# A change to a kernel

A Trainium2 kernel in raw Bass. Each change is traced through the code before it is run; then its result is given, and at the end why.

## The inputs

From the reference program:

~~~python
D_MODEL = 1024
BATCH = 1
SEQ = 1024
DEPTH = 1
DEC_BATCH = 8
DEC_SEQ = 4
PAST_LEN = 1024
PAGE_SIZE = 128
HEAD_DIM = 64
MIX_W = D_MODEL
ATT_W = MIX_W // 2
SB_HEADS = ATT_W // HEAD_DIM
SB_BIAS_INIT = -7.0
CONV_CH = MIX_W - ATT_W
CONV_WIDTH = 31
IN_W = 3 * ATT_W + 2 * CONV_CH
Q_BLOCK = 128
N_EXPERTS = 16
N_EXPERT_GROUPS = 4
EXPERTS_PER_GROUP = N_EXPERTS // N_EXPERT_GROUPS
TOP_K = 2
D_EXPERT = D_MODEL // 2
EPS = 1e-6
kernel_name = 'hymba_stickbreak_conformer_moe_step'
_drawn_inputs = setup_inputs
def setup_inputs(seed: int = 0) -> dict:
    key = jax.random.key(seed)
    ks = jax.random.split(key, 32)
    f32 = jnp.float32
    n_pages = PAST_LEN // PAGE_SIZE
    n_used = DEC_BATCH * n_pages
    n_pool = n_used + n_used // 4
    nrm = lambda k, shape, s: jax.random.normal(k, shape, f32) * s
    page_table = jax.random.permutation(ks[5], n_pool)[:n_used].reshape(DEC_BATCH, n_pages).astype(jnp.int32)
    return {
        'x_prompt': nrm(ks[0], (BATCH, SEQ, D_MODEL), 1.0),
        'x_sample': nrm(ks[1], (DEC_BATCH, DEC_SEQ, D_MODEL), 1.0),
        'cache_k': nrm(ks[2], (DEPTH, n_pool, PAGE_SIZE, SB_HEADS, HEAD_DIM), 1.0),
        'cache_v': nrm(ks[3], (DEPTH, n_pool, PAGE_SIZE, SB_HEADS, HEAD_DIM), 1.0),
        'state_conv': nrm(ks[4], (DEPTH, DEC_BATCH, CONV_WIDTH - 1, CONV_CH), 0.5),
        'page_table': page_table,
        'c_prompt': nrm(ks[6], (BATCH, D_MODEL), 1.0),
        'c_sample': nrm(ks[7], (DEC_BATCH, D_MODEL), 1.0),
        'w_ada': nrm(ks[8], (DEPTH, D_MODEL, 6 * D_MODEL), 0.5 * D_MODEL ** -0.5),
        'b_ada': nrm(ks[9], (DEPTH, 6 * D_MODEL), 0.02),
        'norm_mix': 1.0 + nrm(ks[10], (DEPTH, D_MODEL), 0.05),
        'norm_ffn': 1.0 + nrm(ks[11], (DEPTH, D_MODEL), 0.05),
        'w_in': nrm(ks[12], (DEPTH, D_MODEL, IN_W), D_MODEL ** -0.5),
        'q_norm': 1.0 + nrm(ks[13], (DEPTH, HEAD_DIM), 0.05),
        'k_norm': 1.0 + nrm(ks[14], (DEPTH, HEAD_DIM), 0.05),
        'sb_bias': SB_BIAS_INIT + nrm(ks[25], (DEPTH, SB_HEADS), 0.1),
        'conv_w': nrm(ks[15], (DEPTH, CONV_WIDTH, CONV_CH), CONV_WIDTH ** -0.5),
        'conv_b': nrm(ks[16], (DEPTH, CONV_CH), 0.02),
        'conv_ln_g': 1.0 + nrm(ks[17], (DEPTH, CONV_CH), 0.05),
        'conv_ln_b': nrm(ks[18], (DEPTH, CONV_CH), 0.02),
        'w_out': nrm(ks[19], (DEPTH, MIX_W, D_MODEL), MIX_W ** -0.5),
        'w_router': nrm(ks[20], (D_MODEL, N_EXPERTS), D_MODEL ** -0.5),
        'b_router': nrm(ks[21], (N_EXPERTS,), 0.01),
        'w_gate': nrm(ks[22], (DEPTH, N_EXPERTS, D_MODEL, D_EXPERT), D_MODEL ** -0.5),
        'w_up': nrm(ks[23], (DEPTH, N_EXPERTS, D_MODEL, D_EXPERT), D_MODEL ** -0.5),
        'w_down': nrm(ks[24], (DEPTH, N_EXPERTS, D_EXPERT, D_MODEL), D_EXPERT ** -0.5),
    }
def setup_inputs(seed=0):
    import zlib
    import numpy as np
    out = dict(_drawn_inputs(seed))
    spreads = {}
    factors = {'cache_k': 7.533,
     'cache_v': 5.912,
     'q_norm': 8.0,
     'sb_bias': 6.979,
     'conv_b': 5.156,
     'conv_ln_g': 4.128,
     'conv_ln_b': 8.0}
    for name, (base, spread) in spreads.items():
        noise = np.random.default_rng([zlib.crc32(name.encode()), seed]).standard_normal(out[name].shape)
        drawn = base * np.exp(spread * noise) if base else spread * noise
        out[name] = jnp.asarray(drawn.astype(out[name].dtype))
    for name, factor in factors.items():
        out[name] = (out[name] * factor).astype(out[name].dtype)
    return out
~~~

## The kernel

This version passes the check below. Parts that the changes do not touch are left out, as marked.

~~~python
from contextlib import ExitStack
import concourse.bass as bass
from concourse import mybir
F32 = mybir.dt.float32
BF16 = mybir.dt.bfloat16
I32 = mybir.dt.int32
ALU = mybir.AluOpType
ACT = mybir.ActivationFunctionType
AX_X = mybir.AxisListType.X
P = 128
EPS = 1e-6
NEG = -1.0e30
# ... lines 13 to 15 left out
    def put(self, ins):
        self.n += 1
        ins.then_inc(self.sem, 1)
    def wait(self, back=0):
        if self.n - back > 0:
            self.eng.wait_ge(self.sem, self.n - back)
# ... lines 22 to 25 left out
def decoder_step(nc, x_prompt, x_sample, cache_k, cache_v, state_conv, page_table, c_prompt, c_sample,
# ... lines 27 to 31 left out
    DB, DS = x_sample.shape[:2]
    NS = DB * DS
    NPOOL, PAGE, H, HD = cache_k.shape[1:]
    NPG = page_table.shape[1]
    PAST = NPG * PAGE
    AW = H * HD
    CW, CC = conv_w.shape[1:]
# ... lines 39 to 46 left out
    NPAIR = H // 2
# ... lines 48 to 59 left out
    assert AW == 512 and CC == 512 and D == 1024 and PAGE == P and NS == 32 and F == 512
# ... lines 61 to 63 left out
    qT_d = nc.dram_tensor("qT_d", [NPAIR, P, SEQ], F32).ap()
    kT_d = nc.dram_tensor("kT_d", [NPAIR, P, SEQ], F32).ap()
# ... lines 66 to 79 left out
    with ctx:
        def sb(name, shape, dt=F32):
            return ctx.enter_context(nc.sbuf_tensor(name, shape, dt))
        def sem(name):
            return ctx.enter_context(nc.semaphore(name))
        big = sb("big", [P, 24576])
# ... lines 86 to 90 left out
        identf = sb("identf", [P, P])
        identb = sb("identb", [P, P], BF16)
        causal = sb("causal", [P, P], BF16)
        before = sb("before", [P, P], BF16)
        onesb = sb("onesb", [P, P], BF16)
        q_of_row = sb("q_of_row", [DS, H, DS], BF16)
# ... lines 97 to 104 left out
        pt = sb("pt", [1, DB * NPG], I32)
        st = sb("st", [P, 64])
        qTs = sb("qTs", [P, NPAIR, NS])
        kTs = sb("kTs", [P, NPAIR, NS])
# ... lines 109 to 132 left out
        bank = ctx.enter_context(nc.psum_tensor("bank", [P, 8, 512], F32))
# ... lines 134 to 137 left out
        w_in_sb = big[:, 0:A0].rearrange("p (k n) -> p k n", k=KD)
        c9 = big[0:1 + DB, A0:A0 + D]
        csig = big[0:1 + DB, A0 + D:A0 + 2 * D]
# ... lines 141 to 144 left out
        hrow = big[:, A0:A0 + 2 * D].rearrange("p (s n) -> p s n", s=2)
        hT = big[:, A0 + 2 * D:A0 + 4 * D].rearrange("p (s k n) -> p s k n", s=2, k=KD)
# ... lines 147 to 156 left out
        SX = TAIL + DS
        G0 = NCH * GX
        glu_s = low[:, G0:G0 + NCH * DB * SX].rearrange("p (c b n) -> p c b n", c=NCH, b=DB)
        B0 = G0 + NCH * DB * SX
# ... lines 161 to 164 left out
        ln_a = big[:, 15368:17416].rearrange("p (c n) -> p c n", c=NCH)
        ln_b = big[:, 12288:14336].rearrange("p (c n) -> p c n", c=NCH)
        ln_d = big[:, 14336:14848]
        ln_s = [big[:, 19464:19976], big[:, 14848:15360], big[:, 19976:19976 + NS]]
        stage = big[:, 0:6144].rearrange("p (s w n) -> p s w n", s=2, w=3)
        WIDE = (SEQ, SEQ // 2)
        SG0 = (6144, 6144 + 2 * WIDE[0])
        sig = [[big[:, SG0[w] + h * WIDE[w]:SG0[w] + (h + 1) * WIDE[w]] for h in range(2)] for w in range(2)]
        KP0 = (9216, 9216 + 2 * (WIDE[0] + 1))
        keep = [[big[:, KP0[w] + h * (WIDE[w] + 1):KP0[w] + (h + 1) * (WIDE[w] + 1)] for h in range(2)]
                for w in range(2)]
        AT0 = (12296, 12296 + 2 * WIDE[0])
        aT = [[big[:, AT0[w] + h * WIDE[w]:AT0[w] + (h + 1) * WIDE[w]] for h in range(2)] for w in range(2)]
        O0 = 24576 - NPAIR * TOK
        oT = big[:, O0:].rearrange("p (c n) -> p c n", c=NPAIR)
        KS = PAST // 4
        KN = KS + DS
        S0 = 17416
# ... lines 183 to 195 stand in the diff
        v_pg = low[:, B0:B0 + NPG * AW].rearrange("p (g n) -> p g n", g=NPG)
        w_out_sb = mid[:, :].rearrange("p (k n) -> p k n", k=KD)
        h2T = big[:, 17416:19464].rearrange("p (s k n) -> p s k n", s=2, k=KD)
        sqx = mods[:, :]
        lgT = big[:, 20008:20008 + 2 * P].rearrange("p (s n) -> p s n", s=2)
        lg_strip = bank[:, 6, 2 * P:4 * P].rearrange("p (s n) -> p s n", s=2)
        assert 20008 + 2 * P <= O0 and NT * E <= 2 * P
        x1 = low[:, 0:3 * D].rearrange("p (t n) -> p t n", t=3)
        h2 = [low[:, 3 * D:4 * D], low[:, B0 + 3 * D:B0 + 4 * D]]
        mod2 = low[:, B0:B0 + 3 * D].rearrange("p (w n) -> p w n", w=3)
        gffn = h2[1]
        mod2_s = low[:, G0:G0 + 3 * AC].rearrange("p (w n) -> p w n", w=3)
        gffn_s = low[:, G0 + 3 * AC:G0 + 4 * AC]
# ... lines 209 to 241 left out
        wts = big[:, :].rearrange("p (s n) -> p s n", s=2)
        wg_sb = wts[:, :, 0:4096].rearrange("p s (k n) -> p s k n", k=KD)
        wu_sb = wts[:, :, 4096:8192].rearrange("p s (k n) -> p s k n", k=KD)
        wd_sb = wts[:, :, 8192:12288].rearrange("p s (k n) -> p s k n", k=KF)
        xg = mid[:, 0:2048].rearrange("p (s n) -> p s n", s=2)
        xgT = mid[:, 2048:4096].rearrange("p (s k n) -> p s k n", s=2, k=KD)
        act_t = xt[:, :, 0:F]
        actT = mid[:, 5120:6144].rearrange("p (s k n) -> p s k n", s=2, k=KF)
        y_t = mid[:, 6144:8192].rearrange("p (s n) -> p s n", s=2)
        gate_row = low[:, 0:2 * D].rearrange("p (s n) -> p s n", s=2)
        xb = low[:, 2 * D:4 * D].rearrange("p (s n) -> p s n", s=2)
        phase = sem("phase")
        settled = sem("settled")
        names = ("c_in const_in pool_const c_sig c_silu cT_ps cT_sb st_ps st_sb ada_used rows_done late_used "
                 "late_rows mod1_in modT_ps modT_sb qkw_in "
# ... lines 257 to 263 stand in the diff
                 "v_in dve_c pool_c").split()
        S = {n: sem(n) for n in names}
        first = ("x_sq x_var x_rstd h_ready hT_ps hT_sb mm_chunk sg_done glu_done qk_sq qk_var qk_rstd qk_scaled "
                 "qk_done v_done post_ps glu_sb q_sb").split()
        third = ("ln_mean ln_cent ln_sq ln_var ln_dv ln_std ln_norm ln_sig ln_done mod2_in mix_mm x1_tmp x1_done "
# ... lines 269 to 275 stand in the diff
                   "lgT_ps": ("c_sig", 1), "lgT_sb": ("rows_done", 2)}
        S |= {n: S[m] for n, (m, _) in (routing | merging).items()}
        MM_ALL = NCHUNK * NTP + 1
        counted = {"hT_sb": 2 * NT, "mm_chunk": MM_ALL, "post_ps": 3 * NT}
        N0 = {n: counted.get(m, NT) for n, m in zip(third, first, strict=True)}
        N0 |= {n: n0 for n, (_, n0) in (routing | merging).items()}
        ada_in = [sem(f"ada_in{i}") for i in range(NEARLY)]
        late_in = [sem(f"late_in{i}") for i in range(NLBUF)]
        brow_in = [sem(f"brow_in{i}") for i in range(2)]
        rows_stored = [sem(f"rows_stored{i}") for i in range(2)]
        x_in = [sem(f"x_in{i}") for i in range(2)]
        kv_st = [sem(f"kv_st{i}") for i in range(2)]
        stage_in = [sem(f"stage_in{i}") for i in range(2)]
        k_in = ada_in
# ... lines 290 to 330 left out
        U = NPAIR * NTP
        CYCLES = U // 2
        assert NTP == 8 and NPG == 8 and DB == 8 and CYCLES == 2 * DB and KS == 2 * PAGE
# ... lines 334 to 357 left out
        def _(sp):
# ... lines 359 to 363 left out
            sp.dma_start(c9[1:1 + DB, :], c_sample).then_inc(S["c_in"], 16)
# ... lines 365 to 398 left out
            half_b = DB // 2
# ... lines 400 to 403 left out
            for j in range(4):
                const(bs[NS * j:NS * (j + 1), :], bass.AP(sb_bias.tensor, 0, [[1, H], [0, DS], [1, 1]]))
# ... lines 406 to 422 left out
            def store_tile(t):
                s = t % 2
                sp.wait_ge(S["qk_done"], t + 1)
                sp.dma_start(kp_out[t * P:(t + 1) * P, :], qk_t[:, s, AW:]).then_inc(kv_st[s], 16)
# ... lines 427 to 431 left out
                sp.dma_start(qT_d.rearrange("c p n -> p c n")[:, :, t * P:(t + 1) * P],
                             qT_t.rearrange("p (c n) -> p c n", c=NPAIR)).then_inc(S["qkT_st"], 16)
                sp.wait_ge(S["k_sb"], t + 1)
                sp.dma_start(kT_d.rearrange("c p n -> p c n")[:, :, t * P:(t + 1) * P],
                             kT_t.rearrange("p (c n) -> p c n", c=NPAIR)).then_inc(S["qkT_st"], 16)
            def store_sample():
# ... lines 438 to 442 left out
                for j in range(4):
                    sp.dma_start(bass.AP(new_conv_sample.tensor, (TAIL - DS) * CC + j * P,
                                         [[TAIL * CC, DB], [CC, DS], [1, P]]),
# ... lines 446 to 451 left out
            for t in range(NT):
# ... lines 453 to 462 left out
                if t == 2:
                    sp.dma_start(new_conv_sample[0, :, 0:TAIL - DS, :], state_conv[0, :, DS:TAIL, :])\
# ... lines 465 to 484 left out
            with sp.Fori(0, DB) as b:
                pages = []
                for g in range(NPG):
                    pages.append(sp.value_load(pt[0:1, bass.ds(b * NPG + g, 1)], min_val=0, max_val=NPOOL - 1))
                    sp.wait_ge(S["kt_ps"], 8 * b + g + 1)
                    sp.dma_start(k_pg[g], ck[bass.ds(pages[g], 1), :, :]
                                 .rearrange("a p n -> (a p) n")).then_inc(k_in[g], 16)
                sp.wait_ge(S["s_pv"], b + 1)
                for g in range(NPG):
                    sp.dma_start(v_pg[:, g, :], cv[bass.ds(pages[g], 1), :, :].rearrange("a p n -> (a p) n"))\
                        .then_inc(S["v_in"], 16)
                sp.dma_start(v_new, vs_out[bass.ds(b * DS, DS), :]).then_inc(S["v_in"], 16)
# ... lines 497 to 517 left out
            sp.wait_ge(S["s_mm"], DB)
            for k in range(KD):
                sp.dma_start(w_out_sb[:, k, :], w_out[0, k * P:(k + 1) * P, :])\
                    .then_inc(S[("w_attn_in", "w_conv_in")[k // NPAIR]], 16)
            load_x2(0)
            sp.wait_ge(S["s_pv"], DB + 1)
# ... lines 524 to 529 left out
            for w in range(3):
                base = ((2, 4, 3)[w] - 2) * NS * D
                for j in range(4):
                    sp.dma_start(mod2_s[NS * j:NS * (j + 1), w, :],
                                 bass.AP(mods_d.tensor, base + D + AC * j, [[D, DB], [0, DS], [1, AC]]))\
# ... lines 535 to 591 left out
        def _(pool):
            c = Chain(pool, S["pool_c"])
            c.put(pool.memset(identf[:, :], 0.0))
# ... lines 595 to 604 left out
            for m in (identf, identb):
                ins = pool.affine_select(out=m[:, :], in_=m[:, :], compare_op=ALU.not_equal, fill=1.0, base=0,
                                         pattern=[[-1, P]], channel_multiplier=1)
                if m is identf:
# ... lines 609 to 613 left out
            pool.affine_select(out=q_of_row[:, :, :], in_=q_of_row[:, :, :], compare_op=ALU.not_equal, fill=1.0,
                               base=0, pattern=[[0, H], [-1, DS]], channel_multiplier=1)
            for v, base, step in ((ramp_i[:, 0:NC], 0, 1), (ramp_i[:, NC:NC + EG], EG, -1),
                                  (ramp_i[:, NC + EG:NC + EG + E], E, -1),
                                  (ramp_i[:, NC + EG + E:NC + EG + E + NCAP], 0, UR),
                                  (ramp_i[:, NC + EG + E + NCAP:NC + EG + E + NCAP + NT], 1, 1),
                                  (ramp_i[:, NC + EG + E + NCAP + NT:], 1, 1)):
                pool.iota(v, pattern=[[step, v.shape[1]]], base=base, channel_multiplier=0)
            pool.wait_ge(S["pool_const"], 1)
            for j in range(4):
                c.wait()
                own = strip_sum[:, 0:NS]
                c.put(pool.tensor_copy(own, identf[:, 0:NS]) if j == 0 else
                      pool.tensor_tensor(own, own, identf[:, NS * j:NS * (j + 1)], ALU.add))
# ... lines 628 to 633 stand in the diff
            def rstd_x(t):
                pool.wait_ge(S["x_var"], t + 1)
                pool.tensor_tensor(st[:, 2 + t % 2:3 + t % 2], st[:, t % 2:t % 2 + 1], mhalf[:, 0:1], ALU.pow)\
                    .then_inc(S["x_rstd"], 1)
            rstd_x(0)
            rstd_x(1)
            for t in range(NT):
                pool.wait_ge(S["qk_var"], t + 1)
                pool.tensor_tensor(st[:, 32:48], st[:, 16:32], mhalf[:, :], ALU.pow).then_inc(S["qk_rstd"], 1)
                if t + 2 < NT:
                    rstd_x(t + 2)
                pool.wait_ge(S["qk_scaled"], t + 1)
                if t == 0:
                    pool.wait_ge(S["const_in"], 16 * N_CONST)
# ... lines 648 to 652 left out
            y_smp = cvT[:, :, SEQ:TOK].rearrange("p c (b n) -> p c b n", b=DB)
            t_smp = cv_tmp.rearrange("p (c b n) -> p c b n", c=NCH, b=DB)
            def per_channel(k):
                return cw[:, :, k:k + 1].unsqueeze(3).broadcast_to([P, NCH, DB, DS])
            c.put(pool.tensor_tensor(y_smp, glu_s[:, :, :, 0:DS], per_channel(0), ALU.mult))
            for tap in range(1, CW):
                c.put(pool.tensor_tensor(t_smp, glu_s[:, :, :, tap:tap + DS], per_channel(tap), ALU.mult))
# ... lines 660 to 750 left out
        def _(act):
# ... lines 752 to 755 left out
            nc.scalar.activation(cT[:, :, 0:1 + DB],
                                 bank[:, 0, 0:KD * 16].rearrange("p (k n) -> p k n", k=KD)[:, :, 0:1 + DB],
                                 ACT.Copy).then_inc(S["cT_sb"], 1)
# ... lines 759 to 765 left out
            def norm_x(t):
                act.wait_ge(S["x_rstd"], t + 1)
                act.wait_ge(S["x_sq"], t + 1)
                nc.scalar.activation(hrow[:, t % 2, :], xt[:, t % 2, :], ACT.Copy,
                                     scale=st[:, 2 + t % 2:3 + t % 2]).then_inc(S["h_ready"], 1)
            def evac_hT(t):
# ... lines 772 to 776 left out
                for k in range(KD):
                    jb = NS * (k // 2)
                    ins = nc.scalar.activation(hT[:, t % 2, k, :], flat[:, 2560 + k * P:2560 + (k + 1) * P],
                                               ACT.Identity, scale=modT[:, 1, k % 2, jb:jb + 1],
# ... lines 781 to 787 left out
            def evac_const():
                act.wait_ge(S["st_ps"], 1)
                nc.scalar.activation(cw[:, :, 0:CW + 3],
                                     bank[:, 1, 0:NCH * 64].rearrange("p (k n) -> p k n", k=NCH)[:, :, 0:CW + 3],
                                     ACT.Copy).then_inc(S["st_sb"], 1)
                for j in range(2):
                    for ch in range(NCH):
                        nc.scalar.activation(
                            glu_s[:, ch, 4 * j:4 * j + 4, 0:TAIL],
                            bank[:, (2, 7)[j], ch * 120:(ch + 1) * 120].rearrange("p (b n) -> p b n", b=4),
                            ACT.Copy).then_inc(S["st_sb"], 1)
                nc.scalar.activation(nbb[:, :], bb[:, :], ACT.Copy, scale=-1.0)
                nc.scalar.activation(nbs[:, :], bs[:, :], ACT.Copy, scale=-1.0)
            def evac_post(t):
                if t < NTP:
                    act.wait_ge(S["post_ps"], 3 * t + 1)
                    nc.scalar.activation(glu_x[:, :, TAIL + t * P:TAIL + (t + 1) * P],
                                         bank[:, 7, :].rearrange("p (k n) -> p k n", k=NCH), ACT.Copy)\
                        .then_inc(S["glu_sb"], 1)
                    for j, (dst, done) in enumerate(((qT_t, "q_sb"), (kT_t, "k_sb"))):
# ... lines 808 to 810 left out
                        nc.scalar.activation(dst, bank[:, 5 + j, :], ACT.Copy).then_inc(S[done], 1)
                else:
                    act.wait_ge(S["post_ps"], 3 * t + 3)
                    nc.scalar.activation(glu_s[:, :, :, TAIL:],
                                         bank[:, 7, 0:P].rearrange("p (c b n) -> p c b n", c=NCH, b=DB),
                                         ACT.Copy).then_inc(S["glu_sb"], 1)
                    for j, (dst, done) in enumerate(((qTs, "q_sb"), (kTs, "k_sb"))):
                        nc.scalar.activation(dst[:, :, :],
                                             bank[:, 5 + j, 0:P].rearrange("p (k n) -> p k n", k=NPAIR),
                                             ACT.Copy).then_inc(S[done], 1)
            evac_hT(0)
            for t in range(NTP):
# ... lines 823 to 842 left out
                nc.scalar.activation(v_t[:, s, :], bank[:, 4, :], ACT.Copy).then_inc(S["v_done"], 1)
# ... lines 844 to 852 left out
            nc.scalar.activation(v_t[:, s, 0:P], bank[:, 0, 2 * P:3 * P], ACT.Copy).then_inc(S["v_done"], 1)
# ... lines 854 to 856 left out
            act.wait_ge(S["qbd_done"], 1)
            stage_pair(act, 1)
            def sigmoids(i):
# ... lines 860 to 864 left out
                for h in range(2):
# ... lines 866 to 869 left out
                    nc.scalar.activation(keep[w][h][:, first:first + n], bank[:, 2 * (i % 2) + h, 0:n],
                                         ACT.Sigmoid, scale=-(HD ** -0.5),
                                         bias=nbb[:, 2 * pair + h:2 * pair + h + 1]).then_inc(S["keep_done"], 1)
                for h in range(2):
                    if u >= 2:
                        act.wait_ge(S["at_ps"], 2 * (i - 3) + h + 1)
                    nc.scalar.activation(sig[w][h][:, b0 * P:b1 * P], bank[:, 2 * (i % 2) + h, 0:n], ACT.Sigmoid,
                                         scale=HD ** -0.5, bias=bb[:, 2 * pair + h:2 * pair + h + 1])\
                        .then_inc(S["sig_done"], 1)
            def evac_aT(i):
# ... lines 880 to 882 left out
                for h in range(2):
                    act.wait_ge(S["at_ps"], 2 * i + h + 1)
                    nc.scalar.activation(aT[u % 2][h][:, b0 * P:b1 * P], bank[:, TURN_BANK["a", 2 * i + h], 0:(b1 - b0) * P],
                                         ACT.Copy).then_inc(S["at_sb"], 1)
            def evac_page(n):
                act.wait_ge(S["kt_ps"], 8 + n + 1)
                act.wait_ge(S["s_mm"], n // NPG)
                g = n % NPG
                nc.scalar.activation(kT[:, :, g * P:(g + 1) * P],
                                     bank[:, TURN_BANK["k", n], :].rearrange("p (c n) -> p c n", c=NPAIR),
                                     ACT.Copy).then_inc(S["kt_act"], 1)
            def sigmoids_s(b):
                act.wait_ge(S["s_mm"], b + 1)
                act.wait_ge(S["s_at"], b)
                act.wait_ge(S["s_a"], b)
                for dst, scale, bias, done in ((keep_s, -(HD ** -0.5), nbs, "s_keep"), (sig_s, HD ** -0.5, bs, "s_sig")):
                    nc.scalar.activation(dst[:, 0:KS], bank[:, 7, 0:KS], ACT.Sigmoid, scale=scale, bias=bias[:, :])\
                        .then_inc(S[done], 1)
                    nc.scalar.activation(dst[3 * NS:, KS:KS + DS], bank[3 * NS:, 7, KS:KS + DS], ACT.Sigmoid,
# ... lines 902 to 910 stand in the diff
                nc.scalar.activation(oT[:, pair, qb * P:(qb + 1) * P], bank[:, 6, 0:P], ACT.Copy).then_inc(S["o_sb"], 1)
            def ln_square(j):
                c0, n = LN_COLS[j]
                act.wait_ge(S["ln_cent"], N0["ln_cent"] + j + 1)
                if j >= 1:
                    act.wait_ge(S["ln_sum2"], N0["ln_sum2"] + j)
                nc.scalar.activation(ln_a[:, :, 0:n], cvT[:, :, c0:c0 + n], ACT.Square).then_inc(S["ln_sq"], 1)
            sigmoids(0)
            for c in range(CYCLES):
                if c in (5, 9):
                    act.wait_ge(S["pv_mm"], 2 * c - 2)
                    stage_pair(act, (c + 3) // 4)
                sigmoids(3 * c + 1)
# ... lines 924 to 946 left out
            def ln_gate(j):
# ... lines 948 to 951 left out
                for ch in range(NCH):
                    nc.scalar.activation(ln_b[:, ch, 0:n], cvT[:, ch, c0:c0 + n], ACT.Sigmoid,
                                         scale=cw[:, ch, CW + 1:CW + 2], bias=cw[:, ch, CW + 2:CW + 3])\
# ... lines 955 to 962 left out
            def strip_logits(t):
# ... lines 964 to 967 left out
                nc.scalar.activation(lgT[:, t % 2, 0:n], lg_strip[:, t % 2, 0:n], ACT.Copy).then_inc(S["lgT_sb"], 1)
            ln_gate(0)
            for t in range(NT):
# ... lines 971 to 977 left out
                if t < NTP:
                    for j in range(2):
                        nc.scalar.activation(h2T[:, t % 2, 4 * j:4 * j + 4, :],
                                             bank[:, 4 + j, :].rearrange("p (k n) -> p k n", k=4), ACT.Copy)\
                            .then_inc(S["h2T_sb"], 1)
                else:
                    nc.scalar.activation(h2T[:, t % 2, 0:2, :], bank[:, 4, 0:2 * P].rearrange("p (k n) -> p k n", k=2),
                                         ACT.Copy).then_inc(S["h2T_sb"], 2)
                for j, at in LN_AT.items():
                    if t == at:
                        ln_square(j)
                    if t == at + 1:
                        ln_gate(j)
                if t == LN_AT[2] + 1:
                    nc.scalar.activation(st[:, 60:61], mhalf[:, 0:1], ACT.Exp)
            strip_logits(NT - 1)
# ... lines 994 to 1000 stand in the diff
            nc.scalar.activation(at_row32, at_row, ACT.Copy).then_inc(S["row32_ready"], 1)
            def turned_lo(s):
                nc.scalar.activation(xgT[:, s, 0:4, :],
                                     bank[:, 4, :].rearrange("p (k n) -> p k n", k=4), ACT.Copy)\
                    .then_inc(S["xgT_sb"], 1)
            def gate_sigmoid(s):
                nc.scalar.activation(act_t[:, s, :], bank[:, 2 * s, :], ACT.Sigmoid).then_inc(S["g_sig"], 1)
            act.wait_ge(S["xg_ps"], 1)
            turned_lo(0)
            act.wait_ge(S["g_mm"], 1)
            gate_sigmoid(0)
            act.wait_ge(S["tiles_ready"], 2)
            pairs_used = act.value_load(n_pairs[0:1, 0:1], min_val=1, max_val=MP // 2 - 1)
            def turned_act(t, d):
                act.wait_ge(S["aT_ps"], t + 1)
                act.wait_ge(S["y_mm"], 2 * t + 2)
                nc.scalar.activation(actT[:, d, :, :], bank[:, 4, :].rearrange("p (k n) -> p k n", k=KF), ACT.Copy)\
# ... lines 1018 to 1030 left out
        def _(pe):
            pe.wait_ge(S["pool_const"], 1)
            pe.wait_ge(S["c_silu"], 1)
            for k in range(KD):
                mm = pe.transpose(bank[:, 0, k * 16:k * 16 + 1 + DB], c9[:, k * P:(k + 1) * P],
                                  identf[0:1 + DB, 0:1 + DB])
# ... lines 1037 to 1042 left out
            def turn_rows(w):
                pe.wait_ge(S["rows_done"], w + 1)
                for c in range(2):
                    mm = pe.transpose(bank[:, 7, (2 * w + c) * P:(2 * w + c + 1) * P],
                                      mrow[:, w, c * P:(c + 1) * P], identf[:, :])
# ... lines 1048 to 1061 left out
            def turn_h(t):
# ... lines 1063 to 1068 left out
                for k in range(KD):
                    mm = pe.transpose(bank[:, 5 + k // 4, (k % 4) * P:(k % 4 + 1) * P],
                                      hrow[:, t % 2, k * P:(k + 1) * P], identf[:, :])
                mm.then_inc(S["hT_ps"], 1)
            def turn_post(t):
# ... lines 1074 to 1077 left out
                for ch in range(NCH if t < NTP else 1):
                    mm = pe.transpose(bank[:, 7, ch * P:(ch + 1) * P], glu_t[:, s, ch * P:(ch + 1) * P], identf[:, :])
# ... lines 1080 to 1082 left out
                if t == NTP:
                    pe.wait_ge(S["q_sb"], NTP)
                    pe.wait_ge(S["k_sb"], NTP)
                    for j in range(2):
                        pe.transpose(bank[:, 5 + j, 0:P], qk_t[:, s, j * P:(j + 1) * P], identf[:, :])\
                            .then_inc(S["post_ps"], 1)
                    return
                for j in range(2):
                    for p in range(NPAIR):
                        mm = pe.transpose(bank[:, 5 + j, p * P:(p + 1) * P],
                                          qk_t[:, s, j * AW + p * P:j * AW + (p + 1) * P], identf[:, :])
# ... lines 1094 to 1110 left out
            def turn_const():
                pe.wait_ge(S["const_in"], 16 * N_CONST)
                for ch in range(NCH):
                    pe.transpose(bank[:, 1, ch * 64:ch * 64 + CW + 3], taps_in[0:CW + 3, ch * P:(ch + 1) * P],
                                 identf[0:CW + 3, 0:CW + 3])
                for j in range(2):
                    for ch in range(NCH):
                        mm = pe.transpose(bank[:, (2, 7)[j], ch * 120:(ch + 1) * 120],
                                          state_in[0:120, j, ch * P:(ch + 1) * P], identf[0:120, 0:120])
# ... lines 1120 to 1165 left out
            pe.sem_inc(S["kt_ps"], 8)
            pe.sem_inc(S["s_pv"], 1)
# ... lines 1168 to 1185 left out
            def turn_bank_free(item):
                at = ROUND.index(item)
                if at >= 2:
# ... lines 1189 to 1191 left out
                    elif kind == "k":
                        pe.wait_ge(S["kt_act"], n + 1)
                    else:
                        pe.wait_ge(S["ln_cent"], N0["ln_cent"] + 1)
            def turn_a(i):
                u, b0, b1 = SUB[i]
                for h in range(2):
                    pe.wait_ge(S["a_done"], 2 * i + h + 1)
                    turn_bank_free(("a", 2 * i + h))
                    for kb in range(b0, b1):
                        mm = pe.transpose(bank[:, TURN_BANK["a", 2 * i + h], (kb - b0) * P:(kb - b0 + 1) * P],
                                          sig[u % 2][h][:, kb * P:(kb + 1) * P], identf[:, :])
# ... lines 1204 to 1216 left out
            def turn_page(n):
                b, g = n // NPG, n % NPG
                pe.wait_ge(k_in[g], K0 + 16 * (b + 1))
                turn_bank_free(("k", n))
                for p in range(NPAIR):
                    mm = pe.transpose(bank[:, TURN_BANK["k", n], p * P:(p + 1) * P], k_pg[g][:, p * P:(p + 1) * P],
                                      identf[:, :])
                mm.then_inc(S["kt_ps"], 1)
            def scores_s(b):
                pe.wait_ge(S["kt_act"], NPG * (b + 1))
                if b == 0:
                    pe.wait_ge(S["qbd_done"], 1)
                else:
                    pe.wait_ge(S["s_o"], 2 * b)
                for p in range(NPAIR):
                    for j in range(4):
                        pe.matmul(bank[NS * j:NS * (j + 1), 7, 0:KS], q_bd[:, b, p, :], kT[:, p, j * KS:(j + 1) * KS],
                                  start=(p == 0), stop=(p == NPAIR - 1))
                for p in range(NPAIR):
                    pe.matmul(bank[3 * NS:, 7, KS:KS + DS], q_bd[:, b, p, :], kTs[:, p, b * DS:(b + 1) * DS],
                              start=(p == 0), stop=False)
                pe.matmul(bank[3 * NS:, 7, KS:KS + DS], q_of_row[:, :, :].rearrange("p h i -> p (h i)"),
                          causal[0:DS, 0:DS], start=False, stop=True).then_inc(S["s_mm"], 1)
            def turn_a_s(b):
                pe.wait_ge(S["s_a"], b + 1)
                for i in range(2):
                    pe.transpose(bank[:, 7, i * P:(i + 1) * P], sig_s[:, i * P:(i + 1) * P], identf[:, :])
                pe.transpose(bank[0:DS, 7, 2 * P:3 * P], sig_s[:, KS:KS + DS], identf[:, :]).then_inc(S["s_at"], 1)
# ... lines 1245 to 1262 stand in the diff
                if j >= 1:
                    pe.wait_ge(S["ln_norm"], N0["ln_norm"] + j)
                pe.matmul(bank[:, out_bank, 0:n], mean_of[:, :], ln_s[j][:, 0:n], start=True, stop=True)\
                    .then_inc(S["ln_mean"], 1)
            scores(0)
            for c in range(CYCLES):
                u, b = 2 * c, c // 2
                scores(3 * c + 1)
                if c >= 1:
                    turn_a(3 * c - 1)
                    values(u - 2)
                if c % 2 == 1:
                    turn_a_s(b)
# ... lines 1276 to 1297 left out
            strips_to_o(DB - 1)
            values(U - 1)
            MIX_AT = {t: max(u for u in range(U) if unit(u)[1] == t) + 1 for t in range(NTP)}
            def mix(t, part, halves=(0, 1)):
                if part == 0:
# ... lines 1303 to 1305 left out
                    if t == 0:
                        pe.wait_ge(S["sig_done"], 2 * len(SUB))
                        pe.wait_ge(S["w_attn_in"], 16 * NPAIR)
                else:
                    pe.wait_ge(S["ln_done"], N0["ln_done"] + t // 4 + 1)
                    if t == 0:
                        pe.wait_ge(S["w_conv_in"], 16 * NPAIR)
                cat = oT if part == 0 else cvT
                for cc in halves:
                    for k in range(part * NPAIR, (part + 1) * NPAIR):
                        mm = pe.matmul(bank[:, 2 * (t % 2) + cc, :], cat[:, k % NPAIR, t * P:(t + 1) * P],
# ... lines 1317 to 1319 left out
            def mix_sample():
                pe.wait_ge(S["x1_tmp"], N0["x1_tmp"] + NTP - 1)
                pe.wait_ge(S["s_o"], 2 * DB)
                pe.wait_ge(S["ln_done"], N0["ln_done"] + 3)
                for k in range(KD):
                    cat = oT if k < NPAIR else cvT
                    for j in range(4):
                        mm = pe.matmul(bank[NS * j:NS * (j + 1), 0, 0:AC], cat[:, k % NPAIR, SEQ:TOK],
                                       w_out_sb[:, k, AC * j:AC * (j + 1)], start=(k == 0), stop=(k == KD - 1))
                mm.then_inc(S["mix_mm"], 1)
            def row_sum():
                pe.wait_ge(S["x2_sq"], N0["x2_sq"] + NT)
                pe.matmul(bank[:, 1, 0:1], strip_sum[:, :], st[:, 5:6], start=True, stop=True).then_inc(S["row_sum"], 1)
            def ln_var(j):
                pe.wait_ge(S["ln_sum2"], N0["ln_sum2"] + j + 1)
                if j == 0:
                    pe.wait_ge(S["s_o"], 2 * DB)
# ... lines 1337 to 1344 left out
            def route(t):
# ... lines 1346 to 1348 left out
                for k in range(KD if t < NTP else 2):
                    mm = pe.transpose(bank[:, 4 + k // 4, (k % 4) * P:(k % 4 + 1) * P], h2[t % 2][:, k * P:(k + 1) * P],
                                      identf[:, :])
# ... lines 1352 to 1362 left out
            def router_sum(t):
                n = P if t < NTP else NS
                pe.wait_ge(S["lgT_sb"], N0["lgT_sb"] + t + 1)
                pe.matmul(bank[0:n, 6, t * E:(t + 1) * E], lgT[:, t % 2, 0:n], strip_sum[:, 0:E], start=True, stop=True)\
# ... lines 1367 to 1413 left out
            pe.wait_ge(S["hot_ready"], N0["hot_ready"] + 1)
            pe.wait_ge(S["part_ready"], N0["part_ready"] + 1)
            to_slots(bank[:, 2, 0:2 * MT].rearrange("p (w n) -> p w n", w=2), at_row, lambda a: tile_id[:, a, 0:2, :])
            pe.wait_ge(S["hot_ready"], N0["hot_ready"] + 2)
            pe.wait_ge(S["row32_ready"], N0["row32_ready"] + 1)
            to_slots(bank[:, 3, 0:MT].unsqueeze(1), at_row32, lambda a: tile_w[:, a, :].unsqueeze(1))
            def turn_x(s):
                for k in range(KD):
                    mm = pe.transpose(bank[:, 4 + k // 4, (k % 4) * P:(k % 4 + 1) * P],
                                      xg[:, s, k * P:(k + 1) * P], identf[:, :])
# ... lines 1424 to 1433 left out
            def turn_act(s):
                for k in range(KF):
                    mm = pe.transpose(bank[:, 4, k * P:(k + 1) * P], act_t[:, s, k * P:(k + 1) * P], identf[:, :])
# ... lines 1437 to 1490 left out
        def _(dve):
# ... lines 1492 to 1503 left out
            def sample_hT():
# ... lines 1505 to 1507 left out
                per_seq = [modT[:, w, :, :].rearrange("p c (j b) -> p c j b", j=4)[:, :, :, 1:1 + DB] for w in range(2)]
                for cb in range(2):
                    src = flat[:, 2560:2560 + D].rearrange("p (j c b n) -> p j c b n", j=4, c=2, n=DS)[:, :, cb, 0:DB, :]
                    dst = hT[:, t % 2, :, :].rearrange("p (j c) (b n) -> p j c b n", c=2, n=DS)[:, :, cb, 0:DB, :]
                    c.put(V.tensor_tensor(dst, src, per_seq[1][:, cb].unsqueeze(3).broadcast_to([P, 4, DB, DS]),
                                          ALU.mult))
                    c.wait()
                    V.tensor_tensor(dst, dst, per_seq[0][:, cb].unsqueeze(3).broadcast_to([P, 4, DB, DS]),
# ... lines 1516 to 1627 left out
            c.put(V.memset(keep_s[:, KS:], 1.0))
            c.put(V.memset(sig_s[:, KS:], 0.0))
            c.put(V.memset(left[3 * NS:, :], 1.0))
            c.wait()
            for h in range(H):
                pp = slice(64 * (h % 2), 64 * (h % 2) + 64)
                c.put(V.tensor_copy(q_bd[pp, :, h // 2, h * DS:(h + 1) * DS],
                                    qTs[pp, h // 2, :].rearrange("p (b n) -> p b n", b=DB)))
            c.wait()
            dve.sem_inc(S["qbd_done"], 1)
# ... lines 1638 to 1647 left out
                    kept = keep[w][h][:, first + b0 * P:end][:, ::-1]
                    V.tensor_tensor_scan(kept, kept, kept, 1.0, ALU.mult, ALU.bypass).then_inc(S["scan_done"], 1)
            def weigh(i):
                u, b0, b1 = SUB[i]
                K, w = keys(u), u % 2
                first = WIDE[w] - K + 1
                for h in range(2):
                    dve.wait_ge(S["sig_done"], 2 * i + h + 1)
                    dve.wait_ge(S["scan_done"], 2 * i + h + 1)
                    V.tensor_tensor(sig[w][h][:, b0 * P:b1 * P], sig[w][h][:, b0 * P:b1 * P],
                                    keep[w][h][:, first + b0 * P:first + b1 * P], ALU.mult).then_inc(S["a_done"], 1)
            def stick_s(b):
                dve.wait_ge(S["s_keep"], 2 * b + 2)
# ... lines 1661 to 1676 stand in the diff
                V.tensor_copy(aT_s[:, 0:2 * P], bank[:, 7, 0:2 * P]).then_inc(S["s_at_sb"], 1)
                V.tensor_copy(aT_s[0:DS, 2 * P:3 * P], bank[0:DS, 7, 2 * P:3 * P]).then_inc(S["s_at_sb"], 1)
            def evac_o_s(b):
                dve.wait_ge(S["s_o_ps"], b + 1)
                own = bank[:, 7, 0:NPAIR * 2 * DS].rearrange("p (c n) -> p c n", c=NPAIR)
                for hh in range(2):
                    pp = slice(64 * hh, 64 * hh + 64)
                    V.tensor_copy(oT[pp, :, SEQ + b * DS:SEQ + (b + 1) * DS], own[pp, :, DS * hh:DS * hh + DS])\
                        .then_inc(S["s_o"], 1)
            def conv_tap(tap):
                n0 = SEQ - 2 * P
                for ch in range(NCH):
                    out, x = cvT[:, ch, n0:SEQ], glu_x[:, ch, n0 + tap:SEQ + tap]
# ... lines 1690 to 1725 left out
            evac_o_s(DB - 1)
# ... lines 1727 to 1743 left out
            def ln_diag(j):
                dve.wait_ge(S["ln_std"], N0["ln_std"] + j + 1)
                for i, (c0, n) in enumerate(LN_BLOCKS[j]):
                    V.tensor_scalar(ln_d[0:n, c0:c0 + n], identf[0:n, 0:n], st[0:n, 20 + i:21 + i], float(CC),
# ... lines 1748 to 1916 left out
                m = min(n, MB)
                exps = r_te[:, 0:2 * n].rearrange("p (x t) -> p x t", x=2)
                held = held[:, :].rearrange("p (t x) -> p t x", x=2)
                for x, m in ((0, n), (1, min(n, MB))):
                    c.put(V.tensor_reduce(exps[:, x, 0:m], ends[:, x, 0:m], AX_X, ALU.add))
                c.wait()
                for x, m in ((0, n), (1, min(n, MB))):
                    c.put(V.tensor_scalar(exps[:, x, 0:m], exps[:, x, 0:m], E - 1.0, None, ALU.min))
                c.wait()
                for x, m in ((0, n), (1, min(n, MB))):
                    c.put(V.tensor_copy(held[:, 0:m, x], exps[:, x, 0:m]))
                c.wait()
            experts_of(NFIRST, first_exp)
# ... lines 1930 to 1936 stand in the diff
                               ALU.is_equal))
            dve.sem_inc(S["hot_ready"], 1)
            op(V.tensor_tensor(r_hs, r_hot, r_e.rearrange("p t e -> p (t e)").unsqueeze(1).broadcast_to([P, 2, NT * E]),
                               ALU.mult))
            op(V.tensor_reduce(wgt[:, :, :].rearrange("p j t -> p (j t)"), r_hs.rearrange("p j (t e) -> p (j t) e", e=E),
                               AX_X, ALU.add))
            op(V.tensor_tensor(r_a, wgt[:, 0, :], wgt[:, 1, :], ALU.add))
            op(V.reciprocal(r_b, r_a))
            op(V.tensor_tensor(r_w.rearrange("p (j t) -> p j t", j=2), wgt[:, :, :], r_b.unsqueeze(1).broadcast_to([P, 2, NT]),
                               ALU.mult))
            dve.wait_ge(S["slots_done"], N0["slots_done"] + 1)
            for half, n in ((slice(0, UR), MT), (slice(UR, P), MB)):
                c.put(V.tensor_copy(r_tok[half, 0:n], bank[half, 2, 0:n]))
# ... lines 1950 to 1958 left out
            dve.sem_inc(S["hot_ready"], 1)
# ... lines 1960 to 1969 left out
            op(V.tensor_scalar(idx[:, :, 3], idx[:, :, 2], DS.bit_length() - 1, None, ALU.arith_shift_right))
# ... lines 1971 to 2053 left out
~~~

## The check

Each version is built for the chip and then run in the instruction-level simulator with its race detector on. The run must end, and the outputs must be finite and agree with the reference within bounds. A version can fail by a data race, a semaphore race, a deadlock, NaN or inf, wrong values, a read of memory that it has not written, or a refusal by the build. The simulator fills memory that was never written with NaN and refuses most reads of bytes that still belong to an earlier tile.

## Change 1, to the kernel above

~~~diff
--- before.py
+++ after.py
@@ -183,13 +183,14 @@
         keep_s = big[:, S0:S0 + KN + 1]
         sig_s = big[:, S0 + 264:S0 + 264 + KN]
         aT_s = big[:, S0 + 528:S0 + 528 + 3 * P]
-        o_all = big[:, S0 + 912:S0 + 912 + AW]
+        o_all = big[:, S0 + 912:S0 + 912 + P]
         left = big[:, S0 + 1552:S0 + 1553]
         cv_tmp = big[:, S0 + 1560:S0 + 1560 + P]
         assert S0 + 1560 + P <= O0
         v_new = xt[0:DS, 1, 0:AW]
         q_bd = xt[:, 0, :].rearrange("p (b c n) -> p b c n", b=DB, c=NPAIR)
         strip_sum = sb("strip_sum", [P, P])
+        own_rows = sb("own_rows", [P, NS])
         kT = mid[:, 0:NPAIR * PAST].rearrange("p (c n) -> p c n", c=NPAIR)
         k_pg = [v[:, n0 + g * AW:n0 + (g + 1) * AW]
                 for v, n0 in ((big, 15368), (mid, NPAIR * PAST)) for g in range(NPG // 2)]
@@ -257,7 +258,7 @@
                  "x_sq x_var x_rstd h_ready hT_ps hT_sb mm_chunk sg_done glu_done qk_sq qk_var qk_rstd qk_scaled "
                  "qk_done v_done post_ps glu_sb q_sb k_sb qkT_st conv_st "
                  "qk_mm keep_done sig_done scan_done a_done at_ps at_sb pv_mm o_sb w_attn_in w_conv_in "
-                 "kt_ps kt_act qbd_done s_mm s_keep s_sig s_left s_scan s_a s_at s_at_sb s_pv s_o_all s_o_ps s_o "
+                 "kt_ps kt_act qbd_done s_mm s_keep s_sig eq_ready s_scan s_a s_at s_at_sb s_pv s_o_all s_o_ps s_o "
                  "h2T_sb lg_mm "
                  "tok_ready col_ready exp_ready tiles_ready "
                  "xg_ps xgT_sb xgT_hi g_mm u_mm g_sig g_act act_done aT_ps aT_sb y_mm y_done x1_st "
@@ -269,7 +270,7 @@
                  "x2_sq x2_var x2_rstd h2_done h2_ps").split()
         S |= {n: S[m] for n, m in zip(third, first, strict=True)}
         routing = {"z_ready": ("s_scan", DB), "mask_ready": ("s_a", DB), "rank_ready": ("s_at", DB),
-                   "eq_ready": ("s_left", DB), "part_ready": ("s_keep", 2 * DB), "hot_ready": ("s_at_sb", 2 * DB),
+                   "part_ready": ("s_keep", 2 * DB), "hot_ready": ("s_at_sb", 2 * DB),
                    "row32_ready": ("s_o_all", DB), "slots_done": ("s_o_ps", DB)}
         merging = {"ln_sum": ("c_silu", 1), "ln_sum2": ("cT_ps", 1), "ln_diag": ("cT_sb", 1), "ln_bc": ("st_ps", 1),
                    "conv_done": ("modT_ps", 2), "row_sum": ("modT_sb", 2), "first_in": ("c_in", 32),
@@ -628,6 +629,9 @@
             c.wait()
             for j in range(1, 4):
                 c.put(pool.tensor_copy(strip_sum[:, NS * j:NS * (j + 1)], strip_sum[:, 0:NS]))
+            for p in range(NPAIR):
+                r0 = NS * p + 2 * DS * p
+                c.put(pool.tensor_copy(own_rows[:, 2 * DS * p:2 * DS * (p + 1)], identf[:, r0:r0 + 2 * DS]))
             c.wait()
             pool.iota(part_i[:, :], pattern=[[0, 1]], base=0, channel_multiplier=1).then_inc(S["pool_const"], 1)
             pool.wait_ge(S["pool_const"], 2)
@@ -902,9 +906,8 @@
                                          scale=scale, bias=bias[3 * NS:, :]).then_inc(S[done], 1)
             def evac_o_all(b):
                 act.wait_ge(S["s_pv"], b + 2)
-                act.wait_ge(S["s_left"], b + 1)
                 act.wait_ge(S["s_o_ps"], b)
-                nc.scalar.activation(o_all, bank[:, 7, :], ACT.Copy, scale=left).then_inc(S["s_o_all"], 1)
+                nc.scalar.activation(o_all, bank[:, 7, 0:P], ACT.Copy).then_inc(S["s_o_all"], 1)
             def evac_o(u):
                 pair, qb = unit(u)
                 act.wait_ge(S["pv_mm"], u + 1)
@@ -994,7 +997,7 @@
             join(act, 2)
             act.wait_ge(S["z_ready"], N0["z_ready"] + 1)
             nc.scalar.activation(r_e, r_z, ACT.Exp).then_inc(S["exp_ready"], 1)
-            act.wait_ge(S["eq_ready"], N0["eq_ready"] + 1)
+            act.wait_ge(S["eq_ready"], 1)
             nc.scalar.activation(tile_id[:, :, 0, :], tile_id[:, :, 2, :], ACT.Copy, scale=part[:, 0:1])\
                 .then_inc(S["part_ready"], 1)
             act.wait_ge(S["hot_ready"], N0["hot_ready"] + 1)
@@ -1245,18 +1248,18 @@
             def values_s(b):
                 pe.wait_ge(S["v_in"], 16 * (NPG + 1) * (b + 1))
                 pe.wait_ge(S["s_at_sb"], 2 * (b + 1))
-                for i in range(2):
-                    for j in range(4):
-                        mm = pe.matmul(bank[NS * j:NS * (j + 1), 7, :], aT_s[:, i * P + NS * j:i * P + NS * (j + 1)],
-                                       v_pg[:, 2 * j + i, :], start=(i == 0), stop=(i == 1 and j < 3))
-                pe.matmul(bank[3 * NS:, 7, :], aT_s[0:DS, 2 * P + 3 * NS:3 * P], v_new, start=False, stop=True)\
-                    .then_inc(S["s_pv"], 1)
+                for g in range(NPG):
+                    i, j = g % 2, g // 2
+                    for p in range(NPAIR):
+                        pe.matmul(bank[NS * p:NS * (p + 1), 7, 0:P], aT_s[:, i * P + NS * j:i * P + NS * (j + 1)],
+                                  v_pg[:, g, p * P:(p + 1) * P], start=(g == 0), stop=False)
+                for p in range(NPAIR):
+                    mm = pe.matmul(bank[NS * p:NS * (p + 1), 7, 0:P], aT_s[0:DS, 2 * P + 3 * NS:3 * P],
+                                   v_new[:, p * P:(p + 1) * P], start=False, stop=True)
+                mm.then_inc(S["s_pv"], 1)
             def strips_to_o(b):
                 pe.wait_ge(S["s_o_all"], b + 1)
-                for p in range(NPAIR):
-                    mm = pe.matmul(bank[:, 7, p * 2 * DS:(p + 1) * 2 * DS], o_all[:, p * P:(p + 1) * P],
-                                   strip_sum[:, p * 2 * DS:(p + 1) * 2 * DS], start=True, stop=True)
-                mm.then_inc(S["s_o_ps"], 1)
+                pe.matmul(bank[:, 7, 0:NS], o_all, own_rows[:, :], start=True, stop=True).then_inc(S["s_o_ps"], 1)
             def ln_mean(j, out_bank):
                 n = LN_COLS[j][1]
                 pe.wait_ge(S["ln_sum"], N0["ln_sum"] + LN_SUMMED[j])
@@ -1661,16 +1664,15 @@
                 kept = keep_s[:, 0:KN][:, ::-1]
                 V.tensor_tensor_scan(kept, kept, kept, 1.0, ALU.mult, ALU.bypass).then_inc(S["s_scan"], 1)
                 dve.wait_ge(S["s_scan"], b + 1)
-                dve.wait_ge(S["s_o_all"], b)
                 strip = [slice(NS * j, NS * (j + 1)) for j in range(4)]
                 c.put(V.tensor_copy(left[strip[2], :], keep_s[strip[3], 0:1]))
-                dve.wait_ge(S["s_sig"], 2 * b + 2)
-                V.tensor_tensor(sig_s, sig_s, keep_s[:, 1:KN + 1], ALU.mult).then_inc(S["s_a"], 1)
                 c.wait()
                 c.put(V.tensor_tensor(left[strip[1], :], left[strip[2], :], keep_s[strip[2], 0:1], ALU.mult))
                 c.wait()
-                V.tensor_tensor(left[strip[0], :], left[strip[1], :], keep_s[strip[1], 0:1], ALU.mult)\
-                    .then_inc(S["s_left"], 1)
+                c.put(V.tensor_tensor(left[strip[0], :], left[strip[1], :], keep_s[strip[1], 0:1], ALU.mult))
+                c.wait()
+                dve.wait_ge(S["s_sig"], 2 * b + 2)
+                V.scalar_tensor_tensor(sig_s, sig_s, left, keep_s[:, 1:KN + 1], ALU.mult, ALU.mult).then_inc(S["s_a"], 1)
             def evac_a_s(b):
                 dve.wait_ge(S["s_at"], b + 1)
                 dve.wait_ge(S["s_pv"], b + 1)
@@ -1930,7 +1932,7 @@
             dve.sem_inc(S["tiles_ready"], 1)
             V.tensor_tensor(tile_id[:, :, 2, :], row(unit_no, 2 * NT, NC), r_unit.unsqueeze(2).broadcast_to([P, 2 * NT, NC]),
                             ALU.is_equal).then_inc(S["eq_ready"], 1)
-            dve.wait_ge(S["eq_ready"], N0["eq_ready"] + 1)
+            dve.wait_ge(S["eq_ready"], 1)
             c.put(V.tensor_tensor(tile_id[:, :, 1, :], tile_id[:, :, 2, :],
                                   tile_1.unsqueeze(2).broadcast_to([P, 2 * NT, NC]), ALU.mult))
             op(V.tensor_tensor(at_row, row(unit_no[:, 0:UR], 2 * NT, UR), r_row.unsqueeze(2).broadcast_to([P, 2 * NT, UR]),
~~~

### Trace

**Step 1. Hunks in order.**
- `o_all` shrinks from AW = 512 to P = 128 columns of `big` at S0 + 912 = 18328. A new SBUF tensor `own_rows` [P, NS] is added, 128 bytes per partition.
- `names`: `s_left` gives its place to a semaphore of its own, `eq_ready`.
- `routing`: the alias of `eq_ready` onto `s_left` goes, and with it `N0["eq_ready"]`.
- Pool: four copies from `identf` fill `own_rows` through the `pool_c` chain.
- ACT `evac_o_all`: the `s_left` wait and `scale=left` go. It reads bank 7 columns 0:128.
- ACT: the later `eq_ready` wait becomes 1.
- PE `values_s`: pair p now goes to quadrant p of bank 7, columns 0:128. `strips_to_o` becomes one matmul with `own_rows`.
- DVE `stick_s`: the `s_o_all` wait and the `s_left` increment go. `left` is applied in a `scalar_tensor_tensor` that increments `s_a`.
- DVE: the later `eq_ready` wait becomes 1.

**Step 2. `own_rows`: values and order.** p = 0 gives r0 = 0, columns 0:8 from `identf` columns 0:8. p = 1 gives r0 = 40, columns 8:16 from 40:48. p = 3 gives r0 = 96 + 24 = 120, columns 24:32 from 120:128, in bounds. All 32 columns are written. Thus `own_rows[k, 8p + q]` is 1 exactly at k = 40p + q.

Is `identf` finished when it is read? `pool.wait_ge(S["pool_const"], 1)` and then `c.wait()` in the j loop stand before. The lines that attach that increment are left out, but the j = 0 copy reads the same tensor at the same point. Each core of Pool copies its own partitions, so there is no cross-core read.

Does PE see the writes? The copies use `c.put`; the `c.wait()` after them covers all of them; the iota then increments `pool_const`, and Pool waits for 2 before `rstd_x(0)`. `x_rstd` gates ACT's `norm_x`, which increments `h_ready`; the normalised rows feed `turn_h`, whose wait lines are left out. A further printed path: `qk_rstd` and `x_rstd` from Pool both precede the prompt's q and k. By `o_all`, PE also depends on ACT instructions issued after `norm_x`'s wait on `x_rstd`: `pe.wait_ge(S["s_o_all"], b + 1)`. That closes the order.

**Step 3. `left`, run by hand.** After `s_scan` reaches b + 1, `keep_s[:, 0:1]` holds each strip's whole product. `left[64:96]` takes strip 3's product, `c.wait()`, `left[32:64]` takes left[64:96] times strip 2's, `c.wait()`, `left[0:32]` takes left[32:64] times strip 1's, then the added `c.wait()`. `left[96:128]` is 1.0 from the memset. Every partition is written before `scalar_tensor_tensor` reads it.

The Trainium skill's VectorE page warns that a per-partition scalar written by the preceding instruction is read stale without a semaphore. Here the third product is in `c.put` and the following `c.wait()` waits for it, so the warning is met.

Operands: `sig_s` is 260 columns, `keep_s[:, 1:261]` is 260, `left` is [128, 1], all SBUF fp32 starting at partition 0. The cross-quadrant hang of that page needs two tensor inputs in different quadrants; the two small products have both inputs in strip 2, then both in strip 1. Legal.

Columns 256:260 of strips 0 to 2: sig is 0.0 and keep 1.0 by memset; 0 × left × 1 stays 0, and the scan of ones stays 1. Finite.

**Step 4. The removed waits of `stick_s` and `evac_o_all`.** `s_o_all >= b` guarded `left` against ACT's scaled copy of the previous trip. ACT no longer reads it. The last remaining reader is DVE's own instruction of trip b - 1. Does trip b's write of `left` follow it? `stick_s(b)` waits `s_keep >= 2b + 2`; `sigmoids_s(b)` produces that after `act.wait_ge(S["s_a"], b)`, the completion of that reader. For b = 0 nothing precedes.

The overwrite of `keep_s` by `sigmoids_s(b)` is covered by the same wait, since the reads of column 0 are complete before the instruction carrying `s_a` issues; that of `sig_s`, which PE also reads in `turn_a_s`, is covered by the same wait together with `act.wait_ge(S["s_at"], b)`. `dve.wait_ge(S["s_sig"], 2 * b + 2)` now stands later but still before `sig_s` is touched. No new cycle: `s_sig` needs `s_mm`, `s_at` and `s_a` of earlier trips only, and the chain waits are for earlier DVE work.

**Step 5. `values_s`.** b = 0: `v_in` ≥ 144, `s_at_sb` ≥ 2. g = 0: i = 0, j = 0; g = 5: i = 1, j = 2; g = 7: i = 1, j = 3. `g = 2j + i` matches the previous `v_pg[:, 2 * j + i, :]` and KS = 2 pages per strip. Weights are [128, 32], moving data [128, 128], output 32 × 128. The new keys use `aT_s[0:4, 352:384]`, strip 3, with `v_new` [4, 128].

Could one pair's `start` clear another's bits? The skill's PSUM page says the clear covers the bank on the written quadrants; pair p writes only quadrant p. `start` is true at g = 0 for each p, then 7 accumulating matmuls and a closing one. Eight pages plus the new keys: the sum over strips now happens in PSUM, valid because `left` is already in the weights.

Is bank 7 free? `s_at_sb` says DVE has finished reading it. One `s_pv` increment rides on p = 3's last matmul; the TensorE page says matmuls complete in program order, so it covers the others. `s_pv` still reaches b + 2 after trip b, counting the initial increment; SP's `s_pv >= b + 1` and `evac_a_s`'s likewise keep their meaning. Row groups: the 4-row matmul starts at partition 0, a row group the 128-row matmuls also hold, not a disjoint row tile.

**Step 6. `evac_o_all` and `strips_to_o`.** ACT reads [128, 128]; all four quadrants' columns 0:128 were written. Then out[d, 8p + q] = `o_all[40p + q, d]`. Partition 32p + 8p + q is pair p's row 8p + q, and rows are h·4 + i, so head 2p + q // 4, query q % 4. `evac_o_s` reads for hh = 1 partitions 64:128 and columns 8c + 4..8c + 8: head 2c + 1, its own dims. Correct for hh = 0 also.

The foreign rows are finite and multiply zeros. The matmul waits `s_o_all`, so ACT's bank read is over; ACT's next write to `o_all` waits `s_o_ps >= b`. One `s_o_ps` per trip, DB in all, keeps `slots_done`'s base of 8; `s_o_all` likewise keeps 8.

**Step 7. `eq_ready`.** It now begins at 0 and has one printed increment, at `tile_id[:, :, 2, :]`; both waits ask for 1. No base of DB remains in printed lines. A use of `s_left` or `N0["eq_ready"]` in left-out lines cannot be seen. The number of semaphores is unchanged.

**Step 8. Later owners of the bytes.** `h2T` takes 17416:19464, over `left` and `o_all`. The last `left` read completes with `s_a` = 8, which leads through `s_at`, `s_pv`, `s_o_all` and `s_o`; `mix_sample` and `ln_var` wait `s_o` 16. `o_all` only shrinks. ACT itself issued `evac_o_all(7)`, which follows the last `left` read.

**Step 9. Weighing.** No fault was found. The riskiest new access is the read of `left` as a pointer scalar right after its last write; the added `c.wait()` closes it. Next is PE's first read of `own_rows`, closed by the Pool chain before `pool_const`. The forecast is that the version passes.

Verdict before the run: it passes the check (chance of passing: 88 in 100).

### Result

The version passed the check. It also gave the right result on a Trainium2 chip.

## Why change 1 passed

A near version deadlocked:

~~~text
DeadlockException: Deadlock detected!
simulate(): machine quiescent with 13 timeline(s) still parked — deadlock:
  The program has branches, so an instruction said to be still to come may never run.
  Core 0: ACT is stuck at I-2969 (Activation, kernel.py:1001): s_left (Sem157) is 1 and must be >= 9. Everything found on this core that adds to it has run; DVE I-9019 (TensorTensor, kernel.py:1933) is the last in program order.
  Core 0: DVE is stuck at I-9021 (TensorTensor, kernel.py:1936): s_left (Sem157) is 1 and must be >= 9. Everything found on this core that adds to it has run; DVE I-9019 (TensorTensor, kernel.py:1933) is the last in program order.
[cut]
~~~

From that version to this one:

~~~diff
--- before.py
+++ after.py
@@ -259,5 +259,5 @@
                  "qk_done v_done post_ps glu_sb q_sb k_sb qkT_st conv_st "
                  "qk_mm keep_done sig_done scan_done a_done at_ps at_sb pv_mm o_sb w_attn_in w_conv_in "
-                 "kt_ps kt_act qbd_done s_mm s_keep s_sig s_left s_scan s_a s_at s_at_sb s_pv s_o_all s_o_ps s_o "
+                 "kt_ps kt_act qbd_done s_mm s_keep s_sig eq_ready s_scan s_a s_at s_at_sb s_pv s_o_all s_o_ps s_o "
                  "h2T_sb lg_mm "
                  "tok_ready col_ready exp_ready tiles_ready "
@@ -271,5 +271,5 @@
         S |= {n: S[m] for n, m in zip(third, first, strict=True)}
         routing = {"z_ready": ("s_scan", DB), "mask_ready": ("s_a", DB), "rank_ready": ("s_at", DB),
-                   "eq_ready": ("s_left", DB), "part_ready": ("s_keep", 2 * DB), "hot_ready": ("s_at_sb", 2 * DB),
+                   "part_ready": ("s_keep", 2 * DB), "hot_ready": ("s_at_sb", 2 * DB),
                    "row32_ready": ("s_o_all", DB), "slots_done": ("s_o_ps", DB)}
         merging = {"ln_sum": ("c_silu", 1), "ln_sum2": ("cT_ps", 1), "ln_diag": ("cT_sb", 1), "ln_bc": ("st_ps", 1),
@@ -998,5 +998,5 @@
             act.wait_ge(S["z_ready"], N0["z_ready"] + 1)
             nc.scalar.activation(r_e, r_z, ACT.Exp).then_inc(S["exp_ready"], 1)
-            act.wait_ge(S["eq_ready"], N0["eq_ready"] + 1)
+            act.wait_ge(S["eq_ready"], 1)
             nc.scalar.activation(tile_id[:, :, 0, :], tile_id[:, :, 2, :], ACT.Copy, scale=part[:, 0:1])\
                 .then_inc(S["part_ready"], 1)
@@ -1933,5 +1933,5 @@
             V.tensor_tensor(tile_id[:, :, 2, :], row(unit_no, 2 * NT, NC), r_unit.unsqueeze(2).broadcast_to([P, 2 * NT, NC]),
                             ALU.is_equal).then_inc(S["eq_ready"], 1)
-            dve.wait_ge(S["eq_ready"], N0["eq_ready"] + 1)
+            dve.wait_ge(S["eq_ready"], 1)
             c.put(V.tensor_tensor(tile_id[:, :, 1, :], tile_id[:, :, 2, :],
                                   tile_1.unsqueeze(2).broadcast_to([P, 2 * NT, NC]), ALU.mult))
~~~

The easiest place to break was not the attention arithmetic but a semaphore reused later. In the kernel before the change, `stick_s` added one to `s_left` on each of DB = 8 trips, and routing borrowed that semaphore as `eq_ready` with base 8, waiting for `N0["eq_ready"] + 1` = 9.

The change applies `left` inside `scalar_tensor_tensor`, so the `s_left` increments go. This version therefore gives `eq_ready` its own entry in `names`, removes the `("s_left", DB)` alias, and waits for 1 on ACT and DVE. The single increment on `tile_id[:, :, 2, :]` meets both waits.

The near version kept the alias and the base. Its message shows `s_left` at 1 with 9 required: the one routing increment, DVE I-9019, had run, while ACT I-2969 and DVE I-9021 waited for eight that nothing makes. The code's count and the message decide that case.

The pointer scalar is held by the `c.wait()` between the last product into `left` and the instruction that reads it. The Trainium skill's VectorE page says that consecutive instructions without a semaphore there can read stale values. A version without that `c.wait()` is not run.

The trace in hindsight. One clause is false: step 4 says that `s_sig` needs `s_mm` of earlier trips only, but `sigmoids_s(b)` waits for `s_mm` at b + 1, the same trip's scores. The printed waits of `scores_s(b)` ask nothing of `stick_s(b)`, so its conclusion of no new cycle stands. Step 7 met the near version's risk: the semaphore starts at 0, has one printed increment, and both waits ask for 1. Steps 3 and 4 closed the stale-scalar and reuse risks of `left`, and steps 5 and 6 the quadrant and row mapping: 40p + q, eight pages plus the new keys.

Step 2 left open the unseen attachment of the first `pool_const` increment and the waits of `turn_h`; step 7 left open hidden uses of `s_left` or `N0["eq_ready"]`. The pass shows that neither stops the build or the run, and the race detector reported nothing. The chip's right result was reported separately and does not rest on the simulator.

To carry over. When a change removes the increments of a semaphore that a later phase borrows under another name with a base count, recount that base and each wait built on it, or give the later phase its own semaphore starting at 0.
